# A change to a kernel

A Trainium2 kernel in raw Bass. Each change is traced through the code before it is run; then its result is given, and at the end why.

## The inputs

From the reference program:

~~~python
D_MODEL = 2048
BATCH = 1
SEQ = 256
DEPTH = 1
MEM_LEN = 256
RWKV_HEADS = 16
RWKV_HEAD_DIM = 64
RWKV_WIDTH = RWKV_HEADS * RWKV_HEAD_DIM
ATT_Q_HEADS = 16
ATT_KV_HEADS = 4
ATT_HEAD_DIM = 64
ATT_WIDTH = ATT_Q_HEADS * ATT_HEAD_DIM
ATT_KV_WIDTH = ATT_KV_HEADS * ATT_HEAD_DIM
MIX_WIDTH = RWKV_WIDTH + ATT_WIDTH
WINDOW = 128
BLOCK = 128
DECAY_RANK = 96
ICLR_RANK = 96
VRES_RANK = 64
GATE_RANK = 256
GN_EPS = 64e-5
RWKV_COLS = 3 * RWKV_WIDTH + 2 * DECAY_RANK + 2 * ICLR_RANK + GATE_RANK
IN_COLS = RWKV_COLS + ATT_WIDTH + 2 * ATT_KV_WIDTH
N_BUCKETS = 32
MAX_DISTANCE = 128
XATT_HEADS = 4
XATT_HEAD_DIM = 128
XATT_WIDTH = XATT_HEADS * XATT_HEAD_DIM
N_GROUPS = 4
EXPERTS_PER_GROUP = 8
TOP_K = 2
D_EXPERT = 512
EPS = 1e-6
NEG_INF = -1e30
kernel_name = "hymba_rwkv7_swa_hmoe_encoder"
~~~

The reference program's inputs, by name, type and shape:

~~~text
x: float32 [1, 256, 2048]
mem: float32 [1, 256, 2048]
w_in: float32 [1, 2048, 5248]
shift_prev: float32 [1, 3712]
shift_next: float32 [1, 3712]
decay_w0: float32 [1, 2, 1024]
decay_w2: float32 [1, 2, 96, 1024]
iclr_a0: float32 [1, 2, 1024]
iclr_a2: float32 [1, 2, 96, 1024]
gate_w2: float32 [1, 256, 1024]
vres_v0: float32 [0, 1024]
vres_w1: float32 [0, 1024, 64]
vres_w2: float32 [0, 64, 1024]
k_k: float32 [1, 1024]
k_a: float32 [1, 1024]
r_k: float32 [1, 1024]
ln_x_gain: float32 [1, 1024]
ln_x_bias: float32 [1, 1024]
att_sink: float32 [1, 16]
att_out_gain: float32 [1, 1024]
rel_bias_table: float32 [32, 16]
w_out: float32 [1, 2048, 2048]
norm_mix: float32 [1, 2048]
norm_xatt: float32 [1, 2048]
mem_norm: float32 [1, 2048]
xatt_wq: float32 [1, 2048, 512]
xatt_wk: float32 [1, 2048, 512]
xatt_wv: float32 [1, 2048, 512]
xatt_wo: float32 [1, 512, 2048]
norm_moe: float32 [1, 2048]
router_coarse_w: float32 [1, 2048, 4]
router_coarse_b: float32 [1, 4]
router_fine_w: float32 [1, 2048, 32]
router_fine_b: float32 [1, 4, 8]
expert_w_gate: float32 [1, 4, 8, 2048, 512]
expert_w_up: float32 [1, 4, 8, 2048, 512]
expert_w_down: float32 [1, 4, 8, 512, 2048]
final_norm: float32 [2048]
~~~

## The kernel

This version passes the check below. Parts that the changes do not touch are left out, as marked.

~~~python
import math
from contextlib import ExitStack
import numpy as np
import concourse.bass as bass
from concourse import mybir
F32 = mybir.dt.float32
I32 = mybir.dt.int32
ALU = mybir.AluOpType
ACT = mybir.ActivationFunctionType
AX = mybir.AxisListType
ds = bass.ds
P = 128
D, T, TB = 2048, 256, 2
KD = D // P
C = 1024
CT = C // P
# ... lines 17 to 19 left out
AH = 16
BAND = 3 * P
XH, XD = 4, 128
NE, NG, EPG, F = 32, 4, 8, 512
# ... lines 24 to 28 left out
SLOT = KD * F
ID, BO, MK, SM, SU, ON, IO, TV, LT, HB, TH, IC = 0, 128, 256, 512, 768, 896, 1024, 1088, 1092, 1156, 1157, 1161
# ... lines 31 to 62 left out
class Chain:
# ... lines 64 to 68 left out
    def sync(self):
        self.eng.wait_ge(self.sem, self.base + self.n)
    def link(self, ins):
        self.add(ins)
        self.sync()
    def enter(self, i, per):
        self.before = self.base + self.n
# ... lines 76 to 80 left out
    def leave(self, per, times):
        assert self.n == per, (self.n, per)
        self.base, self.n = self.before + per * times, 0
def encoder(nc, a, out):
    with ExitStack() as ctx:
# ... lines 86 to 89 left out
        ring = sb("ring", [P, 3, SLOT])
        wide = sb("wide", [P, SLOT])
        hnT = wide[:, 0:SLOT // 2].rearrange("p (c t) -> p c t", t=T)
        tokA = sb("tokA", [P, TB, D])
        rest = sb("rest", [P, 40 * T])
        rkv = rest[:, 0:24 * T].rearrange("p (c t) -> p c t", t=T)
# ... lines 96 to 98 left out
        tmp = sb("tmp", [P, 2064])
# ... lines 100 to 105 left out
        ps = ctx.enter_context(nc.psum_tensor("ps", [P, 8, 512], F32))
        ident = cst[:, ID:ID + P]
# ... lines 108 to 118 left out
        raw = tmp[:, 1536:2052].rearrange("p (i t) -> p i t", t=T + 2)
        qT = tokAf[:, 0:2048].rearrange("p (i t) -> p i t", t=T)
        kx = tokAf[:, 2048:3072].rearrange("p (g e t) -> p g e t", g=2, e=2)
        vtok = tokAf[:, 3072:3584].rearrange("p (b n) -> p b n", b=2)
        sht = tokAf[:, 3584:4096].rearrange("p (i t) -> p i t", t=T)
        praw = ring[:, 2, 0:256].rearrange("p (i n) -> p i n", i=2)
        plow = ring[0:2, 2, 256:256 + 4 * DR]
        late = ring[:, 2, :]
        bias = late[:, 0:4 * BAND].rearrange("p (i e j) -> p i e j", i=2, e=2)
        prob = late[:, 1536:2560].rearrange("p (i e j) -> p i e j", i=2, e=2)
        probT = late[:, 2560:3584].rearrange("p (i e b q) -> p i e b q", i=2, e=2, b=2)
# ... lines 130 to 135 left out
        negm = late[:, 5136:5168].rearrange("p (b h) -> p b h", b=2)
        den = late[:, 5168:5200].rearrange("p (b h) -> p b h", b=2)
        skt = late[:, 5200:5232].rearrange("p (b h) -> p b h", b=2)
        sinkb = late[:, 5232:5248]
        yajunk = late[:, 0:2048].rearrange("p (b c) -> p b c", b=2)
        ya = late[:, 5632:7680].rearrange("p (b c) -> p b c", b=2)
        sht_late = late[:, 7680:8192].rearrange("p (i t) -> p i t", t=T)
# ... lines 143 to 160 left out
        ew = tokAf[:, 0:4096].rearrange("p (i t) -> p i t", t=T)
        (KKR, SQ, CS0, CS1, Q0, Q1, QA, E_R0, E_B0, E_A0, E_R1, E_B1, E_A1, KD0, KD1, BON) = range(16)
# ... lines 163 to 205 left out
        wrel = nc.dram_tensor("wrel", (AH, 512), F32)
        h_dram = nc.dram_tensor("h_dram", (T, D), F32)
        FIN = ((0, 0, 0), (0, 0, 1), (0, 1, 0), (0, 1, 1), (1, 0, 0), (1, 0, 1), (1, 1, 0), (1, 1, 1))
# ... lines 209 to 221 stand in the diff
        where = [0, 1, 2] + [(n + 1) % 2 for n in range(3, 11)] + [(n + 1) % 3 for n in range(11, 19)]
        uses = [where[:n + 1].count(where[n]) for n in range(19)]
        static = [where.count(s) for s in range(3)]
        pieces = [8 if n in (3, 4) else 1 for n in range(19)]
        arrived = [16 * sum(pieces[m] for m in range(n + 1) if where[m] == where[n]) for n in range(19)]
        begun = [max(arrived[n] for n in range(19) if where[n] == s) for s in range(3)]
        L_OUT, L_K, L_V, L_Q, L_O = 11, 15, 16, 17, 18
        landed = [sem(f"landed{s}") for s in range(3)]
        used = [sem(f"used{s}") for s in range(3)]
        names = """x_in0 x_in1 first_std first_hn part0 part1 part2 cst_in par_in par_in_pool lora_in rel_in wrel_out bias_in0 bias_in1 x2_in mem_in gain_in route_in
        gathered h_out landed_b up_rest dn_lo dn_hi out_done zeroed prm_tr prm_ok dve_chain dve_chain2 act_chain
        sq_done ln_done std_done rw_nrm rw_vare rw_std hn_done hn_tr hn_ev_a hn_ev_v tile_mm tile_ev tile_sh lora_act
        lora_mm lora_ev v_tr v_ev rel_mm rel_ok sc_mm sc_sum sc_max pr_done pt_tr pt_ev o_mm ya_done ya_sq ya_hn
        ya_tr ya_ev rw_sq rw_n2 rw_bonus_in rw_bon rw_q rw_exp rw_prep rw_n2e rw_y0e rw_gram rw_mask rw_gnow rw_v0 rw_sums rw_pv rw_kv rw_x0
        rw_x0ev rw_pt rw_pte rw_rh rw_tte rw_plus rw_xf rw_xe rw_y0 rw_s rw_se rw_ys rw_yp
        rw_mu rw_dsq rw_var rw_out op_mm op_add xk_mm xk_ev xs_mm xs_max xs_exp xs_p xs_tr xs_trev xo_mm xo_ev
# ... lines 238 to 248 stand in the diff
        PLACE_USES = (3 * NE // 4, 3 * NE // 4, 3 * NE // 4, 3 * NE // 4 - 1)
        OLD = {"w_s": ("sc_sum", 17), "w_step": ("sc_max", 16), "w_t": ("pr_done", 16), "w_s7": ("pt_tr", 16), "w_p1": ("pt_ev", 16)}
# ... lines 251 to 272 left out
        def rows(eng, part, done="par_in"):
# ... lines 274 to 283 left out
            for i, r, src in todo[part::3]:
                dst = plow[r:r + 1] if i == 2 else praw[r:r + src.shape[0], i, 0:src.shape[1]]
                eng.dma_start(dst, src).then_inc(S[done], 16)
        @block.sync
        def _(sp):
# ... lines 289 to 294 left out
            for n in range(19):
                s = where[n]
                src, w = stream[n]
                dst = slot_d(s) if w == D else slot_k(s, w)
# ... lines 299 to 322 left out
            def down(m, e):
                dst = PLACE[m % 4].rearrange("p (h x) -> p h x", h=2)
# ... lines 325 to 328 left out
            def put_ahead(n):
                k0, home = AHEAD[n]
                k1 = AHEAD[n + 1][0] if n + 1 < len(AHEAD) else KD
                sp.dma_start(home, columns("wu", 1)[:, F * k0:F * k1]).then_inc(S["up_rest"], 16)
# ... lines 333 to 363 left out
            sp.wait_ge(used[0], static[0])
# ... lines 365 to 368 left out
            for q in range(4):
                dst = PLACE[3].rearrange("p (k q n) -> p k q n", q=4, n=F)[:, :, q]
                src = a["wg"][1].rearrange("(p k q) n -> p k q n", p=P, q=4)[:, :, q]
                sp.wait_ge(S["xw_mm"], 2 * q + 2)
                if q == 3:
                    sp.wait_ge(S["xs_tr"], XH)
                    put_ahead(2)
                    for b in range(TB):
# ... lines 377 to 384 stand in the diff
            rows_ = a["wd"][1].rearrange("(h p c) n -> p h c n", h=2, p=P)
# ... lines 386 to 434 left out
        def _(pool):
# ... lines 436 to 440 left out
            pool.memset(raw[:, :, T + 1:T + 2], 0.0).then_inc(S["zeroed"], 1)
# ... lines 442 to 445 left out
            pool.wait_ge(used[2], 1)
            for dst, src in ((bucket, a["bucket"]), (relT, a["rel_bias_table"]), (band, a["band"])):
                pool.dma_start(dst, src).then_inc(S["rel_in"], 16)
            pool.dma_start(sinkb, bass.AP(tensor=a["att_sink"].tensor, offset=0, ap=[[0, P], [1, AH]])).then_inc(S["rel_in"], 16)
# ... lines 450 to 460 stand in the diff
            eye = cst[:, IC:IC + CH].unsqueeze(1).broadcast_to([P, 2, CH])
            for n in range(4 * CT):
                pool.wait_ge(S["rw_mask"], n + 1)
                pool.tensor_tensor(PRN[1][:, n % 4, :, 1, :], GB[:, n % 4, :, 0, :], eye, ALU.add).then_inc(S["rw_plus"], 1)
                if n % 4 == 3:
                    for b in range(TB):
# ... lines 467 to 524 left out
        def stat(n, k):
            return st[:, n * 6 + 2 * k:n * 6 + 2 * k + 2]
        NORMS = [(tokA, tokB, tokB, hnT, P_MIX), (memtok, memjunk, memtok, memT, P_MEM),
# ... lines 528 to 532 left out
        def _(act):
# ... lines 534 to 548 left out
            def std(n, turn_, ready, value, width=D):
                act.wait_ge(S[ready], value)
                A(stat(n, 2), stat(n, 0), ACT.Ln, scale=1.0 / width, bias=eps).then_inc(S["ln_done"], 1)
                act.wait_ge(S["ln_done"], 2 + turn_)
                A(stat(n, 2), stat(n, 2), ACT.Exp, scale=-0.5).then_inc(S["std_done"], 1)
            def turned(n):
                dst, g = NORMS[n][3], NORMS[n][4]
# ... lines 556 to 577 left out
            def tile_raw(m, n, rows_):
                act.wait_ge(S["tile_mm"], m + 1)
                if n >= 2:
                    act.wait_ge(S["tile_sh"], n - 1)
                A(raw[0:rows_, n % 2, 1:T + 1], ps[0:rows_, m % 2, 0:T], ACT.Copy).then_inc(S["tile_ev"], 1)
# ... lines 583 to 591 left out
            act.wait_ge(S["tile_sh"], 5)
# ... lines 593 to 595 left out
            for m in range(6, 18):
                act.wait_ge(S["tile_mm"], m)
                src = ps[:, (m - 1) % 2, 0:T]
                if m < 8:
                    A(kx[0:64, m - 6, 0, :], src[0:64], ACT.Copy)
                    A(kx[64:128, m - 6, 1, :], src[64:128], ACT.Copy).then_inc(S["tile_ev"], 1)
                elif m < 10:
                    A(vtok[:, m - 8, :], src, ACT.Copy).then_inc(S["tile_ev"], 1)
                else:
                    A(qT[:, m - 10, :], src, ACT.Copy).then_inc(S["tile_ev"], 1)
# ... lines 606 to 608 left out
            log_and_exp()
            def pt_out(i):
# ... lines 611 to 617 stand in the diff
                for e in range(2):
                    h = 8 * (jq // 4) + jq % 4 + 4 * e
                    ins = A(prob[:, i % 2, e, :], prob[:, i % 2, e, :], ACT.Exp, bias=negm[:, qb, h:h + 1],
                            accum_out=den[:, qb, h:h + 1])
                ins.then_inc(S["pr_done"], 1)
            gam = exps[:, 0:8]
            def exponential(p, n, now=False):
                if n == 0:
                    act.wait_ge(S["rw_q"], p + 1)
                if n == 3 and not now:
                    act.wait_ge(S["rw_gnow"], p)
                if n == 0 and not now:
                    act.wait_ge(S["rw_prep"], p)
                if n in (3, 7):
                    q = slice(0, 3) if n == 3 else slice(5, 8)
                    A(gam[:, q], exps[:, 16:19] if n == 3 else exps[:, 28:31], ACT.Exp, scale=-C0).then_inc(S["rw_exp"], 1)
# ... lines 634 to 636 left out
            def key_norm(p):
                act.wait_ge(S["rw_n2e"], p + 1)
                A(ew[:, SQ], ew[:, SQ], ACT.Ln).then_inc(S["rw_nrm"], 1)
                act.wait_ge(S["rw_nrm"], 2 * p + 1)
                A(ew[:, SQ], ew[:, SQ], ACT.Exp, scale=-0.5).then_inc(S["rw_nrm"], 1)
            def head_std(p):
                act.wait_ge(S["rw_vare"], p + 1)
# ... lines 644 to 651 stand in the diff
                    exp_scores(j)
                if j == 17:
                    act.wait_ge(S["sc_sum"], 17)
                    A(skt, skt, ACT.Exp).then_inc(S["ya_sq"], 1)
                if j == 18:
# ... lines 657 to 672 stand in the diff
                    for n in range(8):
                        exponential(1, n)
                for g in range(4):
                    act.wait_ge(S["rw_x0"], 4 * p + g + 1)
                    A(XB[:, g], ps[:, 2 * g:2 * g + 2, 0:P], ACT.Copy)
                    A(NB[:, g, 0:P], ps[:, 2 * g, P:T], ACT.Copy).then_inc(S["rw_x0ev"], 1)
# ... lines 679 to 853 left out
        def _(dve):
# ... lines 855 to 857 left out
            def normed(n):
                src, _, dst, _, _ = NORMS[n]
# ... lines 860 to 867 left out
            def turned(n):
                dst, g = NORMS[n][3], NORMS[n][4]
# ... lines 870 to 892 left out
            def shift(m, n, dst, col, rows_, scratch):
                dve.wait_ge(S["tile_ev"], m + 1)
                r, o = raw[0:rows_, n % 2], scratch[0:rows_, n % 2]
                dc.link(V.tensor_scalar(o, r[:, 1:T + 1], dprm[0:rows_, col:col + 1], None, ALU.mult))
                dc.link(V.scalar_tensor_tensor(o, r[:, 0:T], prm[0:rows_, P_SP + col:P_SP + col + 1], o, ALU.mult, ALU.add))
                V.scalar_tensor_tensor(dst, r[:, 2:T + 2], prm[0:rows_, P_SN + col:P_SN + col + 1], o, ALU.mult, ALU.add).then_inc(S["tile_sh"], 1)
# ... lines 899 to 902 left out
            V.tensor_tensor(relw, ps[0:AH, 2, :], band, ALU.add).then_inc(S["rel_ok"], 1)
            def o_out(i):
                jq, qb = i // 2, i % 2
# ... lines 906 to 912 stand in the diff
                hs = slice(h, h + 5, 4)
                if qb == 0:
                    dve.wait_ge(S[f"bias_in{jq % 2}"], 16 * (jq // 2 + 1))
                dve.wait_ge(S["sc_mm"], i + 1)
                if i >= 2:
                    dve.wait_ge(S["pt_tr"], i - 1)
# ... lines 919 to 950 stand in the diff
                return prm[:, ds(p + base, 1)]
# ... lines 952 to 956 left out
            def keys(p):
                dc.link(V.tensor_scalar(ew[:, KKR], tile_of(rkv, p + 8), of(P_KK, p), None, ALU.mult))
                V.tensor_tensor(ew[:, SQ], ew[:, KKR], ew[:, KKR], ALU.mult).then_inc(S["rw_sq"], 1)
            def sums(p, z):
                dc.add(V.tensor_tensor_scan(ew[:, CS0 + z], cst[:, SM:SM + T], tile_of(sw[:, z], p), 0.0, ALU.mult, ALU.add))
            def middles():
                dc.sync()
                for z in range(2):
                    dc.add(V.tensor_scalar(th[:, 4 * z:4 * z + 4], ew[:, CS0 + z, CH - 1::CH], 0.5, None, ALU.mult))
            def about():
                dc.sync()
                for z in range(2):
                    thb = th[:, 4 * z:4 * z + 4].unsqueeze(2).broadcast_to([P, NCH, CH])
                    q = ew[:, (Q0, CS1)[z]].rearrange("p (c t) -> p c t", c=NCH)
                    dc.add(V.tensor_tensor(q, ew[:, CS0 + z].rearrange("p (c t) -> p c t", c=NCH), thb, ALU.subtract))
                dc.add(V.tensor_tensor(exps[:, 16:19], th[:, 0:3], th[:, 1:4], ALU.add))
                dc.add(V.tensor_tensor(exps[:, 28:31], th[:, 4:7], th[:, 5:8], ALU.add))
            def before(p):
                dc.sync()
                dc.add(V.tensor_tensor(ew[:, QA], ew[:, Q0], tile_of(sw[:, 0], p), ALU.subtract))
                V.tensor_tensor(ew[:, Q1], tile_of(sw[:, 1], p), ew[:, CS1], ALU.subtract).then_inc(S["rw_q"], 1)
            def scaled_keys(p, part):
                dc.sync()
                for z in range(2):
                    if part == 0:
                        dc.add(V.tensor_scalar(ew[:, KD0 + z], tile_of(aa[:, z], p), of(P_KA, p), dprm[:, ds(p + 30, 1)], ALU.mult, ALU.add))
                    else:
                        dc.add(V.tensor_tensor(ew[:, KD0 + z], ew[:, KD0 + z], tile_of(rkv, p + 8), ALU.mult))
            def bonus_terms(p):
                dc.sync()
                dc.link(V.tensor_tensor(ew[:, BON], ew[:, KD0], ew[:, KD1], ALU.add))
                V.scalar_tensor_tensor(ew[:, BON], ew[:, BON], of(P_RK, p), tile_of(rkv, p), ALU.mult, ALU.mult).then_inc(S["rw_bonus_in"], 1)
            def square_sums(src):
                V.tensor_scalar(ew[:, SQ], src, 1e-24, None, ALU.max).then_inc(S["rw_n2e"], 1)
            def bonus(p, src):
                dc.add(V.tensor_tensor(ew[:, BON], src, tile_of(rkv, p + 16), ALU.mult))
            def key_norms(p):
                dve.wait_ge(S["rw_nrm"], 2 * p + 2)
            def unit_keys():
                dc.sync()
                dc.add(V.tensor_tensor(ew[:, KKR], ew[:, KKR], ew[:, SQ], ALU.mult))
            def products_ar(p, z):
                dve.wait_ge(S["rw_exp"], 2 * p + z + 1)
                dc.sync()
                er, ea = (E_R0, E_A0) if z == 0 else (E_R1, E_A1)
                dc.add(V.scalar_tensor_tensor(AR[:, z, 0, :], ew[:, KKR], -1.0, ew[:, ea], ALU.mult, ALU.mult))
                dc.add(V.tensor_tensor(AR[:, z, 1, :], tile_of(rkv, p), ew[:, er], ALU.mult))
            def products_bk(p, z, signal=True):
                eb = E_B0 if z == 0 else E_B1
                dc.add(V.tensor_tensor(BT[:, z, :], ew[:, KKR], ew[:, eb], ALU.mult))
                dc.link(V.tensor_tensor(KT[:, z, :], ew[:, KD0 + z], ew[:, eb], ALU.mult))
                ins = V.tensor_tensor(BT[:, z, :], BT[:, z, :], tile_of(aa[:, z], p), ALU.mult)
                if z == 1 and signal:
                    ins.then_inc(S["rw_prep"], 1)
                else:
                    dc.link(ins)
            def products_out(z):
                gb = gam[:, 4 * z:4 * z + 4].unsqueeze(2).broadcast_to([P, NCH, CH])
                for m, src in ((0, BT), (1, KT)):
                    ins = V.tensor_tensor(BKh[:, m, z, :].rearrange("p (c t) -> p c t", c=NCH),
                                          src[:, z, :].rearrange("p (c t) -> p c t", c=NCH), gb, ALU.mult)
                    dc.add(ins)
# ... lines 1019 to 1034 left out
            def quotients(p):
                dve.wait_ge(S["rw_exp"], 2 * p)
                for z in range(2):
                    sums(p, z)
                middles()
                about()
                before(p)
# ... lines 1042 to 1060 left out
            def pair_(p, first, last, next_):
# ... lines 1062 to 1108 left out
                if not last:
                    dve.wait_ge(S["rw_prep"], p + 2)
# ... lines 1111 to 1113 left out
                    V.tensor_copy(gam_now, gam).then_inc(S["rw_gnow"], 1)
                dc.sync()
                dve.wait_ge(S["rw_y0e"], p + 1)
# ... lines 1117 to 1160 stand in the diff
                dc.enter(i, PER)
                pair_(i + 1, False, False, True)
                dc.leave(PER, CT - 3)
# ... lines 1164 to 1175 left out
            V.tensor_tensor(W_S2[:, CT - 1], W_S1[:, CT - 1], W_A11[:, CT - 1], ALU.subtract).then_inc(S["w_s7"], 1)
            V.tensor_tensor(W_S3[:, CT - 1], W_A11[:, CT - 1], W_S3[:, CT - 1], ALU.subtract).then_inc(S["w_s7"], 1)
            dve.wait_ge(*later("w_s7", 2))
            V.tensor_tensor(W_S4[:, CT - 1], W_A12[:, CT - 1], W_S2[:, CT - 1], ALU.subtract).then_inc(S["w_s7"], 1)
            def w_op(dst, x, y):
                dve.wait_ge(S["op_add"], w_ops[0])
                w_ops[0] += 1
                ins = V.tensor_copy(dst, x) if y is None else V.tensor_tensor(dst, x, y, ALU.add)
                ins.then_inc(S["op_add"], 1)
            def product(i):
                return ps[:, i, 0:T]
            def w_add(n, b, j, x):
# ... lines 1188 to 1195 stand in the diff
                if n == 0:
                    made(n, 1)
# ... lines 1198 to 1285 left out
            V.tensor_tensor(wr, wr, gains, ALU.mult).then_inc(S["r_wr"], 1)
# ... lines 1287 to 1361 left out
            dc.link(V.tensor_reduce(cnt[:, 5:6], cnt[:, 0:4], AX.X, ALU.add))
            V.tensor_scalar(nblk[:], cnt[:, 5:6], 0.0, None, ALU.add).then_inc(S["r_cntv"], 1)
            def picked(duo):
                dve.wait_ge(S["r_pick"], duo + 1)
# ... lines 1366 to 1372 stand in the diff
            dc.sync()
            dc.link(V.tensor_tensor(w1, w1, pg, ALU.mult))
            dc.link(V.reciprocal(w1, w1))
            dc.link(V.tensor_tensor(w1, w1, stat(3, 2).unsqueeze(2), ALU.mult))
# ... lines 1377 to 1480 left out
        def _(pe):
            mm = nc.tensor.matmul
            tr = nc.tensor.transpose
# ... lines 1484 to 1497 left out
            def landing(n):
                pe.wait_ge(landed[where[n]], arrived[n])
# ... lines 1500 to 1525 left out
            def tile(m, w):
                rows_ = w(0)
                if m >= 2:
                    pe.wait_ge(S["tile_ev"], m - 1)
                for k in range(KD):
                    lhs = w(1, k)
                    if m == 0 and k in (0, 4, 8):
                        pe.wait_ge(S[f"part{k // 4}"], 16)
                    if m == 0 and k == 12:
                        landing(0)
                    if m == 0 and k % 2 == 0:
                        pe.wait_ge(S[("hn_ev_v", "hn_ev_a")[k // 2 % 2]], k // 4 + 1)
                    ins = mm(ps[0:rows_, m % 2, 0:T], lhs, hnT[:, k, :], start=k == 0, stop=k == KD - 1)
                ins.then_inc(S["tile_mm"], 1)
            def cols(s, w, o, n, step=1):
                view = slot_k(s, w)
                return lambda *x: n if x[0] == 0 else view[:, x[1], o:o + (n - 1) * step + 1:step]
            def leave(s, m):
                pe.wait_ge(S["tile_mm"], m)
                pe.sem_inc(used[s], 1)
# ... lines 1546 to 1570 left out
            for b in range(TB):
                pe.wait_ge(S["tile_ev"], 6 + b)
                for k in range(KD):
                    ins = mm(ps[:, 1 - b, 0:T], hnT[:, k, P * b:P * b + P], slot_k(2)[:, k, T:2 * T], start=k == 0, stop=k == KD - 1)
                ins.then_inc(S["tile_mm"], 1)
            leave(2, 9)
            for i in range(CT):
# ... lines 1578 to 1583 left out
                if i == 0:
                    pe.wait_ge(S["rel_in"], 64)
                    mm(ps[0:AH, 2, :], relT, bucket, start=True, stop=True).then_inc(S["rel_mm"], 1)
                else:
                    lora_up(i - 1)
# ... lines 1589 to 1638 stand in the diff
                for b in range(TB):
# ... lines 1640 to 1652 stand in the diff
            for n in range(4):
                v_turn(n)
            def half_of(c):
                return slice(CH * c, CH * c + CH)
            def pair_(p, first, last):
                pe.wait_ge(S["rw_prep"], p + 1)
                for g in range(4):
                    z, b = g // 2, g % 2
                    if g == 0 and first:
                        pe.wait_ge(S["tile_ev"], 41)
# ... lines 1663 to 1832 left out
            def product(n, i, lhs, rhs, ks=range(CT), ends=True):
# ... lines 1834 to 1837 left out
                if ks[-1] == CT - 1:
                    ins.then_inc(S["op_mm"], 1)
# ... lines 1840 to 1844 left out
            def combined_products(n, s1, s2, s3, a22):
# ... lines 1846 to 1850 left out
                product(n, 7, s3, W_B12(n))
                pe.wait_ge(*later("w_t", 4 * n + 3))
# ... lines 1853 to 1859 stand in the diff
                    pe.wait_ge(S["hn_done"], 2)
# ... lines 1861 to 1870 left out
            mm(ps[:, 7, T:2 * T], ones2, DSQ, start=True, stop=True).then_inc(S["rw_var"], 1)
# ... lines 1872 to 1968 left out
            def row_turn(n):
# ... lines 1970 to 1975 left out
                for i in range(4):
                    o = F * (n // 2) + P * i
                    bank = TR_BANK[n] + (n == 7 and i >= 2)
                    ins = tr(ps[:, bank, P * i:P * i + P], tokA[:, b, o:o + P], ident)
                ins.then_inc(S["r_tr"], 1)
            def row_logits(n):
# ... lines 1982 to 1988 stand in the diff
                    ins = mm(ps[:, 6 + b, 0:NR], hnT[:, k, P * b:P * b + P], wr[:, k, :], start=k == 0, stop=k == KD - 1)
# ... lines 1990 to 2046 left out
            def half(x, k):
# ... lines 2048 to 2237 left out
~~~

## The check

Each version is built for the chip and then run in the instruction-level simulator with its race detector on. The run must end, and the outputs must be finite and agree with the reference within bounds. A version can fail by a data race, a semaphore race, a deadlock, NaN or inf, wrong values, a read of memory that it has not written, or a refusal by the build. The simulator fills memory that was never written with NaN and refuses most reads of bytes that still belong to an earlier tile. The race detector takes semaphore waits and drains, with what follows from them, as order. Queue order serves between TensorE's matmuls and transposes, except in the row-tile case below; on another engine it does not order a compute instruction's write after an earlier compute instruction's read, whatever the distance. It also counts as data races, when nothing orders them, two engines on one PSUM bank and 32-partition quadrant, reads included; two matmuls from different row tiles of one tiling mode into one bank and quadrant; and two Pool instructions in which different Q7 cores both read or both write the same 16 partitions, the cores being counted from each operand's start partition. A wait on an engine's compute instruction covers its earlier compute instructions. Most reads of SBUF or PSUM bytes last written under another tensor's name are refused, padding included.

## Change 1, to the kernel above

~~~diff
--- before.py
+++ after.py
@@ -209,13 +209,16 @@
         COMB_BANK = ((0, 2), (3, 1), (0, 2), (3, 1))
         PREV_BANK = ((2, 3), (5, 7), (2, 3), (5, 7))
         LAST_BANK = ((6, 7), (0, 2), (3, 1), (4, 5))
+        BLOCK = (0, 2, 4, 5, 3, 1)
+        TILE = [4 * n + c for n in BLOCK for c in (2, 3, 0, 1)]
+        NB_ = len(BLOCK)
         w_in = a["w_in"].rearrange("(k p) n -> p k n", p=P)
         w_out = a["w_out"].rearrange("(k p) n -> p k n", p=P)
         RC = 3 * C
         RA = RC + 640
         stream = [(w_in[:, :, RC:RC + 384], 384), (w_in[:, :, RC + 384:RC + 640], 256), (w_in[:, :, RA + C:RA + C + F], F)]
         stream += [(w_in[:, :, RA + F * n:RA + F * n + F], F) for n in range(2)]
-        stream += [(w_in[:, :, F * n:F * n + F], F) for n in range(6)]
+        stream += [(w_in[:, :, F * n:F * n + F], F) for n in BLOCK]
         stream += [(w_out[:, :, F * n:F * n + F], F) for n in range(4)]
         stream += [(a[n].rearrange("(k p) n -> p k n", p=P), F) for n in ("xatt_wk", "xatt_wv", "xatt_wq")]
         stream += [(a["xatt_wo"].rearrange("(k p) n -> p k n", p=P), D)]
@@ -238,11 +241,21 @@
         xw_mm xw_add r_wr r_rows r_tr r_ev r_evv r_mm r_m r_pos r_posok r_oh r_ohv r_tab r_tabok r_cnt r_cntv
         m_gate m_sil m_up m_hg m_tr m_xe m_htr m_hT m_dn m_ya m_yv r_oht r_ohtok r_vals r_pick fin_a row_sum comb added w_part gate_rest fin_o pool_step""".split()
         S = {n: sem(n) for n in names}
-        W_ADDS, W_EACH = 48, 12
-        W_BASE = (0, 12, 24, 36, 48, 56, 64)
+        P_ADDS, P_SUMS = 10, 3
+        W_MADE = 7 * NB_
+        W_BASE = tuple(P_ADDS * NB_ + n for n in (0, 12, 24, 36, 48, 56, 64))
+        W_ADDS = W_BASE[4]
         def quarter(i, j):
             return lambda n: slot_k(where[L_OUT + n])[:, CT * i:CT * i + CT, T * j:T * j + T]
         W_B11, W_B12, W_B21, W_B22 = quarter(0, 0), quarter(0, 1), quarter(1, 0), quarter(1, 1)
+        X_A11, X_A12, X_S3, X_A22 = hnT[:, 0:CT, 0:P], hnT[:, CT:KD, 0:P], hnT[:, 0:CT, P:T], hnT[:, CT:KD, P:T]
+        X_S1 = tmp[:, 0:C].rearrange("p (k t) -> p k t", t=P)
+        X_S2 = late[:, 3584:3584 + C].rearrange("p (k t) -> p k t", t=P)
+        X_S4 = (tmp[:, C:C + F].rearrange("p (k t) -> p k t", t=P), late[:, 4608:4608 + F].rearrange("p (k t) -> p k t", t=P))
+        X_U = late[:, 5248:5248 + T].rearrange("p (c t) -> p c t", t=P)
+        P_BANK = {1: 0, 2: 1, 3: 3, 5: 5, 7: 0, 6: 1, 4: 3}
+        S["p_sums"], S["p_t4"] = S["r_wr"], S["r_oh"]
+        P_SUMMED = 4 + P_SUMS * NB_
         PLACE = (ring[:, 2, :], ring[:, 0, :], rest[:, 0:SLOT], ring[:, 1, :])
         PLACE_SEM = (landed[2], landed[0], S["landed_b"], landed[1])
         PLACE_BASE = (begun[2], begun[0], 0, begun[1])
@@ -377,8 +390,9 @@
                         sp.wait_ge(S["r_rows"], 7 + b)
                         sp.dma_start(hv[:, b], tokB[:, b]).then_inc(S["h_out"], 16)
                 sp.dma_start(dst, src).then_inc(S["gate_rest"] if q < 3 else PLACE_SEM[3], 16)
+            sp.wait_ge(S["h_out"], 16 + 16 * TB)
+            put_ahead(4)
             sp.wait_ge(S["gathered"], 16)
-            put_ahead(4)
             put_ahead(3)
             sp.wait_ge(S["r_cntv"], 1)
             blocks = sp.value_load(nblk[0:1, 0:1], min_val=1, max_val=T // CAP)
@@ -450,11 +464,18 @@
             pool.wait_ge(S["rel_ok"], 1)
             pool.dma_start(wrel.ap(), relw).then_inc(S["wrel_out"], 16)
             pool.wait_ge(S["wrel_out"], 16)
+            def fourth_sum(i):
+                pool.wait_ge(S["p_sums"], 4 + P_SUMS * i + 3)
+                pool.tensor_tensor(W_B21(i - NB_), W_B21(i - NB_), W_B22(i - NB_), ALU.subtract).then_inc(S["p_t4"], 1)
             for jq in range(8):
                 if jq >= 2:
                     pool.wait_ge(S["sc_sum"], 2 * jq - 2)
                 toep = bass.AP(tensor=wrel, offset=512 * (8 * (jq // 4) + jq % 4), ap=[[1, P], [4 * 512, 2], [1, BAND]])
                 pool.dma_start(bias[:, jq % 2], toep).then_inc(S[f"bias_in{jq % 2}"], 16)
+                if jq in (2, 4, 6):
+                    fourth_sum(jq // 2 - 1)
+            for i in range(3, NB_):
+                fourth_sum(i)
             pool.wait_ge(S["ya_done"], 18)
             pool.wait_ge(S["ya_sq"], 3)
             pool.memset(late[:, 3072:5632], 0.0).then_inc(S["zeroed"], 1)
@@ -611,7 +632,7 @@
                 act.wait_ge(S["pt_tr"], i + 1)
                 if i >= 2:
                     act.wait_ge(S["o_mm"], i - 1)
-                A(probT[:, i % 2].rearrange("p e b q -> p (e b q)"), ps[:, 6 + i % 2, :], ACT.Copy).then_inc(S["pt_ev"], 1)
+                A(probT[:, i % 2].rearrange("p e b q -> p (e b q)"), ps[:, 6, :], ACT.Copy).then_inc(S["pt_ev"], 1)
             def exp_scores(i):
                 jq, qb = i // 2, i % 2
                 act.wait_ge(S["sc_max"], i + 1)
@@ -644,8 +665,11 @@
                 A(VAR, VAR, ACT.Ln).then_inc(S["rw_std"], 1)
                 act.wait_ge(S["rw_std"], 2 * p + 1)
                 A(VAR, VAR, ACT.Exp, scale=-0.5).then_inc(S["rw_std"], 1)
-            for j in range(24):
-                tile_raw(17 + j, 5 + j, P)
+            def turned_raw(s):
+                act.wait_ge(S["tile_mm"], 19 + s // 2 * 2)
+                act.wait_ge(S["tile_sh"], 4 + s)
+                A(raw[:, (5 + s) % 2, 1:T + 1], ps[:, 7, T * (s % 2):T * (s % 2) + T], ACT.Copy).then_inc(S["tile_ev"], 1)
+            def attention_step(j):
                 if 1 <= j <= 16:
                     pt_out(j - 1)
                 if j < 16:
@@ -657,16 +681,26 @@
                     act.wait_ge(S["ya_done"], 18)
                     for b in range(TB):
                         A(yajunk[:, b, :], ya[:, b, :], ACT.Square, accum_out=stat(4, 0)[:, b:b + 1]).then_inc(S["ya_sq"], 1)
-                if j == 20:
+                if j == 19:
+                    std(4, 1, "ya_sq", 3, C)
                     for n in range(8):
                         exponential(0, n, now=True)
-                    std(4, 1, "ya_sq", 3, C)
-                if j == 21:
+                if j == 20:
                     key_norm(0)
+            for i in range(NB_):
+                if i:
+                    turned_raw(4 * i - 2)
+                    turned_raw(4 * i - 1)
+                for j in range(4 * i, 4 * i + 4):
+                    attention_step(j)
+                turned_raw(4 * i)
+                turned_raw(4 * i + 1)
             for c in range(CT):
                 act.wait_ge(S["ya_tr"], c // 2 * 2 + 2)
                 A(yaT[:, c, :], ps[:, 2 + c // 2, T * (c % 2):T * (c % 2) + T], ACT.Copy,
                   scale=prm[:, P_AG + c:P_AG + c + 1]).then_inc(S["ya_ev"], 1)
+            turned_raw(4 * NB_ - 2)
+            turned_raw(4 * NB_ - 1)
             def pair_(p, first, last, next_):
                 if first:
                     act.wait_ge(S["zeroed"], 4)
@@ -906,7 +940,7 @@
                 h = 8 * (jq // 4) + jq % 4
                 dve.wait_ge(S["o_mm"], i + 1)
                 dst = ya[:, qb, :].rearrange("p (h n) -> p h n", n=64)[:, h:h + 5:4, :]
-                V.tensor_copy(dst, ps[:, 2 + i % 2, 0:P].rearrange("p (e n) -> p e n", e=2)).then_inc(S["ya_done"], 1)
+                V.tensor_copy(dst, ps[:, 2, 0:P].rearrange("p (e n) -> p e n", e=2)).then_inc(S["ya_done"], 1)
             def biased(i):
                 jq, qb = i // 2, i % 2
                 h = 8 * (jq // 4) + jq % 4
@@ -919,32 +953,78 @@
                 pr = prob[:, i % 2]
                 last = BAND - 1 - (P if qb == 0 else 0)
                 keys = slice(last, last - T if last >= T else None, -1)
-                V.scalar_tensor_tensor(pr, ps[:, 4 + i % 2, :].rearrange("p (e j) -> p e j", e=2), 0.125,
+                V.scalar_tensor_tensor(pr, ps[:, 4, :].rearrange("p (e j) -> p e j", e=2), 0.125,
                                        bias[:, jq % 2, :, keys], ALU.mult, ALU.add).then_inc(S["sc_sum"], 1)
                 dve.wait_ge(S["sc_sum"], i + 1)
                 dc.link(V.tensor_reduce(negm[:, qb, hs], pr, AX.X, ALU.max))
                 dc.link(V.tensor_tensor(negm[:, qb, hs], negm[:, qb, hs], sinkb[:, hs], ALU.max))
                 V.tensor_scalar(negm[:, qb, hs], negm[:, qb, hs], -1.0, None, ALU.mult).then_inc(S["sc_max"], 1)
-            def projected(j):
-                shift(17 + j, 5 + j, rkv[:, j, :], j, P, sht if j < 17 else sht_late)
-            dve.wait_ge(S["lora_ev"], CT)
-            dve.wait_ge(S["rel_in"], 64)
-            for j in range(18):
-                projected(j)
-                if j >= 2:
-                    o_out(j - 2)
-                if j < 16:
-                    biased(j)
-            dve.wait_ge(S["sc_max"], 16)
-            V.tensor_tensor(skt, negm, sinkb.unsqueeze(1).broadcast_to([P, 2, AH]), ALU.add).then_inc(S["sc_sum"], 1)
-            projected(18)
-            dve.wait_ge(S["ya_sq"], 1)
-            dc.link(V.tensor_tensor(den, den, skt, ALU.add))
-            dc.link(V.reciprocal(den, den))
-            dve.wait_ge(S["ya_done"], 16)
-            for b in range(TB):
-                y4 = ya[:, b, :].rearrange("p (h n) -> p h n", n=64)
-                V.tensor_tensor(y4, y4, den[:, b, :].unsqueeze(2).broadcast_to([P, AH, 64]), ALU.mult).then_inc(S["ya_done"], 1)
+            def projected(s):
+                shift(17 + s, 5 + s, rkv[:, TILE[s], :], TILE[s], P, sht if s < 16 else sht_late)
+            def normalised():
+                dve.wait_ge(S["ya_sq"], 1)
+                dc.link(V.tensor_tensor(den, den, skt, ALU.add))
+                dc.link(V.reciprocal(den, den))
+                dve.wait_ge(S["ya_done"], 16)
+                for b in range(TB):
+                    y4 = ya[:, b, :].rearrange("p (h n) -> p h n", n=64)
+                    V.tensor_tensor(y4, y4, den[:, b, :].unsqueeze(2).broadcast_to([P, AH, 64]), ALU.mult).then_inc(S["ya_done"], 1)
+            def row_sums():
+                dve.wait_ge(S["lora_ev"], CT)
+                dve.wait_ge(S["wrel_out"], 16)
+                V.tensor_tensor(X_S1, X_S3, X_A22, ALU.add).then_inc(S["p_sums"], 1)
+                dve.wait_ge(S["p_sums"], 1)
+                V.tensor_tensor(X_S2, X_S1, X_A11, ALU.subtract).then_inc(S["p_sums"], 1)
+                dve.wait_ge(S["p_sums"], 2)
+                for h, half in enumerate(X_S4):
+                    ks = slice(4 * h, 4 * h + 4)
+                    ins = V.tensor_tensor(half, X_A12[:, ks], X_S2[:, ks], ALU.subtract)
+                ins.then_inc(S["p_sums"], 1)
+                dve.wait_ge(S["tile_mm"], 17)
+                dve.wait_ge(S["p_sums"], 3)
+                V.tensor_tensor(X_S3, X_A11, X_S3, ALU.subtract).then_inc(S["p_sums"], 1)
+            def p_sum(i, m):
+                n = i - NB_
+                dve.wait_ge(S["p_sums"], 3 + P_SUMS * i + m)
+                x, y, z = ((W_B11, W_B12, W_B11), (W_B12, W_B22, W_B12), (W_B22, W_B22, W_B11))[m - 1]
+                V.tensor_tensor(x(n), y(n), z(n), ALU.subtract).then_inc(S["p_sums"], 1)
+            p_ops = [0]
+            def p_op(dst, x, y=None):
+                dve.wait_ge(S["op_add"], p_ops[0])
+                p_ops[0] += 1
+                ins = V.tensor_copy(dst, x) if y is None else V.tensor_tensor(dst, x, y, ALU.add)
+                ins.then_inc(S["op_add"], 1)
+            def projection_block(i):
+                t0 = 4 * BLOCK[i]
+                def rows_at(b, h):
+                    return rkv[:, t0 + 2 * h:t0 + 2 * h + 2, P * b:P * b + P]
+                def made_product(count, q):
+                    dve.wait_ge(S["op_mm"], 7 * i + count)
+                    return ps[:, P_BANK[q], 0:T].rearrange("p (c t) -> p c t", t=P)
+                dve.wait_ge(landed[where[5 + i]], arrived[5 + i])
+                p_op(X_U, made_product(1, 1))
+                p_sum(i, 1)
+                if i:
+                    projected(4 * i - 2)
+                    projected(4 * i - 1)
+                attention_step(4 * i)
+                p_op(rows_at(0, 0), X_U, made_product(2, 2))
+                p_sum(i, 2)
+                p_op(rows_at(0, 1), made_product(3, 3))
+                p_sum(i, 3)
+                attention_step(4 * i + 1)
+                five = made_product(4, 5)
+                p_op(rows_at(0, 1), rows_at(0, 1), five)
+                p_op(rows_at(1, 1), five)
+                attention_step(4 * i + 2)
+                p_op(X_U, X_U, made_product(6, 6))
+                p_op(rows_at(0, 1), rows_at(0, 1), X_U)
+                p_op(X_U, X_U, made_product(6, 7))
+                p_op(rows_at(1, 1), rows_at(1, 1), X_U)
+                p_op(rows_at(1, 0), X_U, made_product(7, 4))
+                attention_step(4 * i + 3)
+                projected(4 * i)
+                projected(4 * i + 1)
             gam, gam_now = exps[:, 0:8], exps[:, 8:16]
             th = exps[:, 20:28]
             def of(base, p):
@@ -1117,44 +1197,59 @@
                 dve.wait_ge(S["rw_ys"], 6 * p + 6)
                 dc.link(V.tensor_tensor(Yp[:, CH:T], Yp[:, CH:T], ps[:, 5, T + CH:2 * T], ALU.add))
                 V.tensor_tensor(Yp[:, 0:T - CH], Yp[:, 0:T - CH], ps[:, 7, T:2 * T - CH], ALU.add).then_inc(S["rw_yp"], 1)
-            projected(19)
-            keys(0)
-            for z in range(2):
-                sums(0, z)
-            middles()
-            about()
-            before(0)
-            projected(20)
-            dve.wait_ge(S["std_done"], 1)
-            for b in range(TB):
-                V.tensor_scalar(ya[:, b, :], ya[:, b, :], stat(4, 2)[:, b:b + 1], None, ALU.mult).then_inc(S["ya_hn"], 1)
-            projected(21)
-            dve.wait_ge(S["rw_n2"], 1)
-            square_sums(ps[:, 7, 0:T])
-            for part in range(2):
-                scaled_keys(0, part)
-            bonus_terms(0)
-            projected(22)
-            key_norms(0)
-            unit_keys()
-            for z in range(2):
-                products_ar(0, z)
-                products_bk(0, z, signal=False)
-            dc.sync()
-            V.tensor_copy(gam_now, gam).then_inc(S["rw_gnow"], 1)
-            dve.wait_ge(S["rw_gnow"], 1)
-            for z in range(2):
-                products_out(z)
-            dve.wait_ge(S["rw_bon"], 1)
-            bonus(0, ps[:, 7, 0:T])
-            dc.sync()
-            dve.sem_inc(S["rw_prep"], 1)
-            projected(23)
+            def attention_step(j):
+                if 2 <= j <= 17:
+                    o_out(j - 2)
+                if j < 16:
+                    biased(j)
+                if j == 17:
+                    dve.wait_ge(S["sc_max"], 16)
+                    V.tensor_tensor(skt, negm, sinkb.unsqueeze(1).broadcast_to([P, 2, AH]), ALU.add).then_inc(S["sc_sum"], 1)
+                if j == 18:
+                    normalised()
+                    keys(0)
+                    for z in range(2):
+                        sums(0, z)
+                    middles()
+                    about()
+                    before(0)
+                if j == 19:
+                    dve.wait_ge(S["std_done"], 1)
+                    for b in range(TB):
+                        V.tensor_scalar(ya[:, b, :], ya[:, b, :], stat(4, 2)[:, b:b + 1], None, ALU.mult).then_inc(S["ya_hn"], 1)
+                if j == 20:
+                    dve.wait_ge(S["rw_n2"], 1)
+                    square_sums(ps[:, 6, 0:T])
+                    for part in range(2):
+                        scaled_keys(0, part)
+                    bonus_terms(0)
+                if j == 21:
+                    key_norms(0)
+                    unit_keys()
+                    for z in range(2):
+                        products_ar(0, z)
+                        products_bk(0, z, signal=False)
+                    dc.sync()
+                    V.tensor_copy(gam_now, gam).then_inc(S["rw_gnow"], 1)
+                    dve.wait_ge(S["rw_gnow"], 1)
+                    for z in range(2):
+                        products_out(z)
+                if j == 22:
+                    dve.wait_ge(S["rw_bon"], 1)
+                    bonus(0, ps[:, 6, 0:T])
+                    dc.sync()
+                    dve.sem_inc(S["rw_prep"], 1)
+                    keys(1)
+                    quotients(1)
+            dve.wait_ge(S["rel_in"], 64)
+            row_sums()
+            for i in range(NB_):
+                projection_block(i)
+            projected(4 * NB_ - 2)
+            projected(4 * NB_ - 1)
             for n in range(4):
                 dve.wait_ge(S["v_tr"], n + 1)
                 V.tensor_copy(Vtok[:, n % 2, F * (n // 2):F * (n // 2) + F], ps[:, 6 + n % 2, :]).then_inc(S["v_ev"], 1)
-            keys(1)
-            quotients(1)
             pair_(0, True, False, True)
             PER = 41
             with dve.Fori(0, CT - 3) as i:
@@ -1188,8 +1283,8 @@
                 o = F * n + T * j
                 w_op(tokA[:, b, o:o + T], tokA[:, b, o:o + T], x)
             def made(n, count):
-                dve.wait_ge(S["op_mm"], 7 * n + count)
-            w_ops = [0]
+                dve.wait_ge(S["op_mm"], W_MADE + 7 * n + count)
+            w_ops = [P_ADDS * NB_]
             dve.wait_ge(S["x2_in"], 16)
             for n in range(4):
                 dve.wait_ge(landed[where[L_OUT + n]], arrived[L_OUT + n])
@@ -1366,7 +1461,7 @@
                 dve.wait_ge(S["m_tr"], 4 * duo + 1)
                 V.tensor_scalar(sidx[:], ps[:, 7, 0:1], BIG, None, ALU.add).then_inc(S["r_cnt"], 1)
             picked(0)
-            dve.wait_ge(S["r_oh"], 1)
+            dve.wait_ge(S["r_oh"], NB_ + 1)
             pg, w1, w2, ex = rs(78, 1), rs(74, 1), rs(76, 1), rs(108, 1)
             dc.add(V.tensor_reduce(pg, ce, AX.X, ALU.add))
             dc.add(V.tensor_scalar(w1, ex, 1.0, None, ALU.add))
@@ -1589,50 +1684,99 @@
             lora_up(CT - 1)
             def scores(i):
                 jq, qb = i // 2, i % 2
-                if i >= 2:
-                    pe.wait_ge(S["sc_sum"], i - 1)
-                mm(ps[:, 4 + i % 2, :], qT[:, jq, P * qb:P * qb + P], kx[:, jq // 4].rearrange("p e t -> p (e t)"), start=True, stop=True).then_inc(S["sc_mm"], 1)
+                if i >= 1:
+                    pe.wait_ge(S["sc_sum"], i)
+                mm(ps[:, 4, :], qT[:, jq, P * qb:P * qb + P], kx[:, jq // 4].rearrange("p e t -> p (e t)"), start=True, stop=True).then_inc(S["sc_mm"], 1)
             def turn_p(i):
                 pe.wait_ge(S["pr_done"], i + 1)
-                if i >= 2:
-                    pe.wait_ge(S["pt_ev"], i - 1)
+                if i >= 1:
+                    pe.wait_ge(S["pt_ev"], i)
                 for e in range(2):
                     for b in range(TB):
                         o = P * (2 * e + b)
-                        ins = tr(ps[:, 6 + i % 2, o:o + P], prob[:, i % 2, e, P * b:P * b + P], ident)
+                        ins = tr(ps[:, 6, o:o + P], prob[:, i % 2, e, P * b:P * b + P], ident)
                 ins.then_inc(S["pt_tr"], 1)
             def values(i):
                 G = i // 8
                 pe.wait_ge(S["pt_ev"], i + 1)
-                if i >= 2:
-                    pe.wait_ge(S["ya_done"], i - 1)
+                if i >= 1:
+                    pe.wait_ge(S["ya_done"], i)
                 for e in range(2):
                     for b in range(TB):
-                        ins = mm(ps[:, 2 + i % 2, 64 * e:64 * e + 64], probT[:, i % 2, e, b, :],
+                        ins = mm(ps[:, 2, 64 * e:64 * e + 64], probT[:, i % 2, e, b, :],
                                  vtok[:, b, 64 * (2 * G + e):64 * (2 * G + e) + 64], start=b == 0, stop=b == 1)
                 ins.then_inc(S["o_mm"], 1)
             ones2 = cst[:, BO:BO + P]
-            for j in range(24):
-                n = 5 + j // 4
-                if j % 4 == 0:
-                    landing(n)
-                tile(17 + j, cols(where[n], F, P * (j % 4), P))
-                if j % 4 == 3:
-                    leave(where[n], 18 + j)
-                if j == 0:
-                    pe.wait_ge(S["lora_ev"], CT)
+            def attention_step(j):
                 if 2 <= j <= 17:
                     values(j - 2)
                 if 1 <= j <= 16:
                     turn_p(j - 1)
                 if j < 16:
                     scores(j)
-                if j == 20:
+                if j == 19:
                     pe.wait_ge(S["rw_sq"], 1)
-                    mm(ps[:, 7, 0:T], ones2, ew[:, SQ], start=True, stop=True).then_inc(S["rw_n2"], 1)
-                if j == 22:
+                    mm(ps[:, 6, 0:T], ones2, ew[:, SQ], start=True, stop=True).then_inc(S["rw_n2"], 1)
+                if j == 21:
                     pe.wait_ge(S["rw_bonus_in"], 1)
-                    mm(ps[:, 7, 0:T], ones2, ew[:, BON], start=True, stop=True).then_inc(S["rw_bon"], 1)
+                    mm(ps[:, 6, 0:T], ones2, ew[:, BON], start=True, stop=True).then_inc(S["rw_bon"], 1)
+            def turn_tile(s):
+                pe.wait_ge(S["op_add"], P_ADDS * (s // 4) + (9 if s % 4 < 2 else 10))
+                pe.wait_ge(S["tile_ev"], 17 + s // 2 * 2)
+                for b in range(TB):
+                    o = T * (s % 2) + P * b
+                    ins = tr(ps[:, 7, o:o + P], rkv[:, TILE[s], P * b:P * b + P], ident)
+                ins.then_inc(S["tile_mm"], 1)
+            def ready(i, q):
+                done, sums = P_ADDS * i, 4 + P_SUMS * i
+                if q == 1:
+                    if i == 0:
+                        pe.wait_ge(S["tile_ev"], 17)
+                    else:
+                        pe.wait_ge(S["op_add"], done - 2)
+                if q == 3:
+                    if i == 0:
+                        pe.wait_ge(S["p_sums"], 3)
+                    else:
+                        pe.wait_ge(S["op_add"], done)
+                if q == 5:
+                    pe.wait_ge(S["p_sums"], sums + 1)
+                if q == 7:
+                    pe.wait_ge(S["p_sums"], sums + 2)
+                    pe.wait_ge(S["op_add"], done + 1)
+                if q == 6:
+                    pe.wait_ge(S["p_sums"], sums + 3)
+                    pe.wait_ge(S["op_add"], done + 2)
+                if q == 4:
+                    pe.wait_ge(S["p_t4"], i + 1)
+                    pe.wait_ge(S["op_add"], done + 3)
+            def x_part(q, k):
+                if q == 3:
+                    return X_S4[k // 4][:, k % 4]
+                return {1: X_A11, 2: X_A12, 5: X_S1, 7: X_S3, 6: X_S2, 4: X_A22}[q][:, k]
+            W_PART = {1: W_B11, 2: W_B21, 3: W_B22, 5: W_B11, 7: W_B12, 6: W_B22, 4: W_B21}
+            ORDER = (1, 2, 3, 5, 7, 6, 4)
+            for i in range(NB_):
+                landing(5 + i)
+                for step in range(7 * CT):
+                    q, k = ORDER[step // CT], step % CT
+                    if k == 0:
+                        ready(i, q)
+                    ins = mm(ps[:, P_BANK[q], 0:T], x_part(q, k), W_PART[q](i - NB_)[:, k], start=k == 0, stop=k == CT - 1)
+                    if k == CT - 1:
+                        ins.then_inc(S["op_mm"], 1)
+                    if step == CT - 1 and i:
+                        turn_tile(4 * i - 2)
+                        turn_tile(4 * i - 1)
+                    if step == 13 and i == 0:
+                        pe.wait_ge(S["lora_ev"], CT)
+                    if step % 14 == 13:
+                        attention_step(4 * i + step // 14)
+                turn_tile(4 * i)
+                turn_tile(4 * i + 1)
+                pe.wait_ge(S["op_mm"], 7 * i + 7)
+                pe.sem_inc(used[where[5 + i]], 1)
+            pe.wait_ge(S["op_add"], P_ADDS * NB_)
             pe.wait_ge(S["ya_done"], 18)
             pe.wait_ge(S["ya_hn"], 2)
             for c in range(CT):
@@ -1640,13 +1784,16 @@
                     o = T * (c % 2) + P * b
                     ins = tr(ps[:, 2 + c // 2, o:o + P], ya[:, b, P * c:P * c + P], ident)
                 ins.then_inc(S["ya_tr"], 1)
+            turn_tile(4 * NB_ - 2)
+            turn_tile(4 * NB_ - 1)
             def v_turn(n):
                 b = n % 2
                 if n < 2:
                     pe.wait_ge(S["rw_prep"], 1)
+                    pe.wait_ge(S["tile_ev"], 41)
                 else:
                     pe.wait_ge(S["v_ev"], n - 1)
-                    pe.wait_ge(S["tile_sh"], 29)
+                    pe.wait_ge(S["tile_sh"], 21)
                 for c in range(4):
                     ins = tr(ps[:, 6 + b, P * c:P * c + P], rkv[:, 16 + 4 * (n // 2) + c, P * b:P * b + P], ident)
                 ins.then_inc(S["v_tr"], 1)
@@ -1853,7 +2000,7 @@
                 product(n, 6, s2, W_B22(n))
                 pe.wait_ge(*later("w_t", 4 * n + 4))
                 product(n, 4, a22, W_B21(n))
-                pe.wait_ge(S["op_mm"], 7 * n + 7)
+                pe.wait_ge(S["op_mm"], W_MADE + 7 * n + 7)
                 pe.sem_inc(used[where[L_OUT + n]], 1)
             def memory_turn(r):
                 if r == 0:
@@ -1982,7 +2129,7 @@
                 b = n % 2
                 pe.wait_ge(S["r_ev"], n + 1)
                 if n == 0:
-                    pe.wait_ge(S["r_wr"], 1)
+                    pe.wait_ge(S["r_wr"], P_SUMMED + 1)
                 if n == 7:
                     pe.wait_ge(S["r_evv"], 1)
                 for k in range(4 * (n // 2), 4 * (n // 2) + 4):
~~~

### Trace

1. Hunks in order.
- Setup: `BLOCK`, `TILE`, `NB_` = 6; the six r/k/v blocks stream in order 0, 2, 4, 5, 3, 1.
- Names: `P_ADDS` 10, `P_SUMS` 3, `W_MADE` 42, shifted `W_BASE`, views `X_*` over hnT, tmp and `late`, `P_BANK`, aliases `p_sums`=`r_wr` and `p_t4`=`r_oh`.
- SP: `put_ahead(4)` moves behind `h_out` 48.
- Pool: `fourth_sum` between the bias loads and before the `late` memset.
- ACT: probability copies use bank 6; tiles come from bank 7 through `turned_raw`; attention steps are regrouped.
- DVE: scores read bank 4 and outputs bank 2; `row_sums`, `p_sum`, `p_op`, `projection_block`, and `attention_step` to 22.
- PE: seven products per block in banks 0, 1, 3, 5, `turn_tile` in bank 7, attention in 2, 4, 6.
- Later thresholds: `op_mm` + 42, `op_add` + 60, `r_wr` 23, `r_oh` 7.

2. Is the seven-product algebra right? The row sums give S1 = A21+A22, S2 = S1−A11, S4 = A12−S2 and S3 = A11−A21. `p_sum` 1 makes B11 = B12−B11 (T1), 2 makes B12 = B22−B12 (T3), 3 makes B22 = B22−T1 (T2). Pool makes B21 = B21−T2, the negative of T4, so `rows_at(1, 0)` = U + P4 carries the right sign. Quarter (0,0) = P1+P2; (0,1) = P3+P5+P1+P6; (1,1) = P5+P1+P6+P7. These are the Winograd identities.

3. Are the tiles turned after completion? In a block, ops 3, 4, 7 finish (0,1), ops 5, 9 finish (1,1), op 2 finishes (0,0) and op 10 finishes (1,0). `TILE` takes columns 2, 3, 0, 1, and `turn_tile` waits for op 9 on the first two and op 10 on the others. Tile s=0 waits `op_add` 9, s=2 waits 10, s=22 waits 60. That agrees.

4. Are the product banks reused safely? Bank 0 holds P1 then P7: P7 waits `done + 1`, the reader of P1, and the next P1 waits `done - 2`, op 8, the last read of P7. Bank 1: P6 waits op 2; the next P2 follows the wait for op 8, beyond op 6. Bank 3: P4 waits op 3, and the next P3 waits op 10. Bank 5: P5 waits on `p_sum(i,1)`, issued after the previous block's ops 4 and 5. For i=0, `tile_ev` 17 covers banks 0 and 1, and `p_sums` 3 follows DVE's `lora_ev` wait. Closed.

5. Do weight sums overwrite live operands? `p_sum(i,1)` follows `made_product(1, 1)`, so P1 has read B11. `p_sum(i,3)` follows `made_product(3, 3)`, so P3 has read B22. Pool's overwrite of B21 waits `4 + 3*i + 3`, so P2 is done. For i=0 the counts are 4, 5, 6, 7; for i=5 they are 19 to 22. Pool rejoins PE through `p_t4` i+1, and `used` is raised only after `op_mm` 7i+7. Closed.

6. Can Pool's position deadlock? At jq=2 it needs `sc_sum` 2, given by steps 0 and 1 of block 0, then `p_sums` 7, also before step 1. P4 of block 0 starts at step index 48, after attention step 2, so nothing Pool needs lies behind P4. At jq=4 it needs `sc_sum` 6, step 5, inside block 1 at index 27. At jq=6 it needs `sc_sum` 10, step 9 of block 2. Bias for jq=3 is issued after `fourth_sum(0)` and is first needed at step 6. No cycle appears there.

7. Single-bank attention: `scores(i)` waits `sc_sum` i, `turn_p(i)` waits `pt_ev` i, `values(i)` waits `ya_done` i. Bank 7 turns: a pair at s waits `tile_ev` 17 + s, so both halves of the previous pair are copied. That closes.

8. Do the new `late` views live long enough? `X_S2` is `late[:, 3584:4608]`, the second half of S4 is 4608:5120, and `X_U` is 5248:5504. They sit between `probT` (ends 3584), `negm` (5136), `sinkb` (ends 5248) and `ya` (5632), so there is no overlap with those. Some small views in that gap are in left-out lines 130 to 135; `row_sums` waits `wrel_out` 16 before writing.

9. The Pool queue continues after the last weight sum:
`for i in range(3, NB_): fourth_sum(i)`, then `pool.wait_ge(S["ya_done"], 18)`, `pool.wait_ge(S["ya_sq"], 3)`, `pool.memset(late[:, 3072:5632], 0.0)`.
That memset covers all of `X_S2`, the second half of S4 and all of `X_U`. What holds it until block 5 has finished with them?

10. Take block 5 (attention steps 20 to 23). `ya_done` 18 comes from `normalised()` at step 18, in block 4. `ya_sq` 3 comes from `skt` at step 17 and the two squares at step 18, also block 4. `fourth_sum(5)` waits `p_sums` 4+15+3 = 22, raised by `p_sum(5, 3)`. Pool then does B21−B22 and proceeds to the memset.

11. PE in block 5 runs P6 with `x_part` `6: X_S2`. Its waits are `p_sums` 22 and `op_add` 52. So P6 and Pool's `fourth_sum(5)` are released by the same `p_sums` value, and Pool has no wait on `op_mm` 41 or 42. P4 waits for Pool's `p_t4` 6, but that orders Pool before PE, not PE's P6 before the memset. The read of `X_S2` and the memset of the same bytes are unordered.

12. DVE is worse placed. After `p_sum(5, 3)` it still executes ops 56 to 60: `p_op(X_U, X_U, made_product(6, 6))`, the adds of `X_U`, and `p_op(rows_at(1, 0), X_U, made_product(7, 4))`. The final one needs P4, which itself needs Pool's `p_t4`. Nothing makes Pool wait for `op_add` 60 before zeroing `X_U`. The Pool hunk is contiguous from `wrel_out` to the memset, so no unseen line intervenes. The Trainium skill's overview says engines run in parallel and synchronise only through semaphores, so program position gives nothing.

13. Could the old waits imply it? Before the change `late` held only attention data at that moment, and `ya_done`/`ya_sq` covered it. The new tenants last until block 5, while those counters are reached in block 4. The ordering fails on every schedule as far as the detector is concerned.

14. Remaining places. `ew` overlays qT, kx, vtok and sht: `keys(0)` starts at step 18 after `o_out(15)`, and `sht` gives way to `sht_late` from s=16. `P_SUMMED` 22 and `r_oh` 7 agree with the added increments. Placement of `AR`, `BT` and `exps` is in left-out lines.

15. Weighing: the algebra, banks and counts hold. The forecast is that the detector finds Pool's memset of `late[:, 3072:5632]` unordered against block 5's P6 read of `X_S2` and DVE's uses of `X_U`. If the zeros land early the values would also be wrong, but the data race would be met first.

Verdict before the run: it fails with a data race (chance of passing: 5 in 100).

### Result

The version failed with a data race.

~~~text
RaceCondition: Single-core race (core 0)
WRITE(ring) without proper synchronization with prior op READ(ring) which is PE instruction #975, but this WRITE is only synchronized with PE instructions through #957.
Prior Instruction I-5535 :  PE Matmult wait:S[op_add]>=52 out=[dt.float32@ps_set+512:[[4096, 128], [1, 256]]] in=[dt.float32@ring_set+12544:[[24576, 128], [1, 256]], dt.float32@ring_set+19968:[[24576, 128], [1, 128]]] start_tensor_calc=True stop_tensor_calc=False tile_size=(128, 128) tile_position=(0, 0) 
Current Instruction I-591 :  PL Memset wait:S[ya_sq]>=3 out=[dt.float32@ring_set+19456:[[24576, 128], [1, 2560]]] mode=Const constant=0  update:S[zeroed]++1
~~~

## Trying a fix

Step 11 found it: PE #975, with `op_add>=52`, is block 5's first P6 matmul, reading `X_S2` at ring+19968 = 16384+3584. Pool's memset starts at 19456 = 16384+3072; its order stops at #957. The repair needs `op_add` 60, which also covers step 12's `X_U`.

~~~diff
--- before.py
+++ after.py
@@ -479,4 +479,5 @@
             pool.wait_ge(S["ya_done"], 18)
             pool.wait_ge(S["ya_sq"], 3)
+            pool.wait_ge(S["op_add"], P_ADDS * NB_)
             pool.memset(late[:, 3072:5632], 0.0).then_inc(S["zeroed"], 1)
             eye = cst[:, IC:IC + CH].unsqueeze(1).broadcast_to([P, 2, CH])
~~~

Addition 60 follows the wait for `op_mm` 42 and is the last use of `X_U`, so it closes both PE's and DVE's uses. Block 5 needs Pool only through `p_t4` 6, issued earlier; the printed `zeroed` wait is in the later `pair_`, so no cycle appears. Later `op_add` increments are chained behind 60. The main risk is a second fault, likely from left-out placements of `AR`, `BT` or `exps` against `tmp`. Chance of passing: 70 in 100.

The patched version passed the check.

The run confirms that waiting for `op_add` 60 ends the race and brings no deadlock; the patched version was not run on a chip. The patch cures the fault: 60 is the addition that last reads `X_U`, so no smaller `op_add` count covers `X_U`; the P6 read that the message names would be covered from 56 on, since that addition waits for `op_mm` 41. It gives up the memset's overlap with the end of block 5, which was the fault itself, and no part of the change. The forecast's worry about `AR`, `BT` and `exps` was a guess at left-out lines.

## Why change 1 failed

The deciding rule is the check's: semaphore waits and drains, with what follows from them, are the order between engines. Before the change the memset had the same two waits, but the tiles multiplied `hnT` itself, which lies in `wide`, so no r/k/v product read `late`. The Trainium skill's overview also says that engines run in parallel unless a semaphore orders them, so a chip could multiply by zeros; not run.

The trace in hindsight. The forecast was right, by the true cause: steps 9 to 11 found the memset, its early counters and the P6 read.

Step 13 has one false phrase: "`late` held only attention data at that moment". There `sht_late`, scratch for the tile shifts, was also in `late`, at 7680:8192, outside the memset. The conclusion stands.

Step 12's `X_U` overlap is a second real hazard that the message does not name. The patched version orders it too; the `X_U` pair alone was not run.

The pass of the patched version bears out steps 2 to 7 for the simulator. Steps 8 and 14 left placements in left-out lines open; the pass covers these as well.

To carry over. When new operands are laid into a region that another engine later clears, recheck that clear's waits against the last use of each new operand, since counters chosen for the old tenants may be reached before the new ones are finished.
